# A change to a kernel

A Trainium2 kernel in raw Bass. Each change is traced through the code before it is run; then its result is given, and at the end why.

## The inputs

From the reference program:

~~~python
D_MODEL = 1024
BATCH = 1
SEQ = 256
DEPTH = 1
HEAD_DIM = 64
GRID_W = 64
NA_HEADS = 8
NA_KH_MAX = 8
NA_KW = 16
NA_QCB = NA_KW
NA_SPAN = 2 * NA_KW
SW_HEADS = 8
SW_KV_HEADS = 2
SW_WINDOW = 128
SW_BLOCK = 128
T5_BUCKETS = 32
T5_MAX_DIST = 128
FFN_HIDDEN = -(-8 * D_MODEL // (3 * 256)) * 256
A_W = NA_HEADS * HEAD_DIM
B_QW = SW_HEADS * HEAD_DIM
B_KVW = SW_KV_HEADS * HEAD_DIM
IN_WIDTHS = [A_W, A_W, A_W, B_QW, B_KVW, B_KVW, D_MODEL, D_MODEL]
IN_WIDTH = sum(IN_WIDTHS)
IN_SPLITS = list(np.cumsum(IN_WIDTHS)[:-1])
RMS_EPS = 1e-6
NEG_INF = -1e30
CHUNK = 64
MIX_WIDTH = D_MODEL
RET_WIDTH = MIX_WIDTH // 2
RWKV_WIDTH = MIX_WIDTH - RET_WIDTH
RET_HEADS = 4
RET_HEAD_DIM = RET_WIDTH // RET_HEADS
RWKV_HEAD_DIM = 64
RWKV_HEADS = RWKV_WIDTH // RWKV_HEAD_DIM
DECAY_LORA = 64
AAA_LORA = 64
GATE_LORA = 128
RWKV_COLS = 3 * RWKV_WIDTH + DECAY_LORA + AAA_LORA + GATE_LORA
IN_COLS = 4 * RET_WIDTH + RWKV_COLS
N_GROUPS = 4
EXPERTS_PER_GROUP = 8
TOP_K = 2
def setup_inputs(seed=0):
    out = dict(first_inputs(seed))
    for name, value in second_inputs(seed + 1).items():
        if name != "x":
            out[name + "_2"] = value
    return out
def setup_inputs(seed=0):
    import zlib
    import numpy as np
    out = dict(_drawn_inputs(seed))
    spreads = {}
    factors = {'q_norm_a': 3.502,
     'k_norm_a': 3.23,
     'q_norm_b': 4.144,
     'k_norm_b': 4.974,
     'sink_b': 6.514,
     't5_table': 3.097,
     'ret_gn_gain_2': 3.738,
     'rwkv_k_k_2': 3.939,
     'rwkv_gn_gain_2': 7.001,
     'norm2_gain_2': 2.877,
     'b_route_group_2': 8.0,
     'b_route_expert_2': 3.577,
     'final_norm_gain_2': 2.852}
    for name, (base, spread) in spreads.items():
        noise = np.random.default_rng([zlib.crc32(name.encode()), seed]).standard_normal(out[name].shape)
        drawn = base * np.exp(spread * noise) if base else spread * noise
        out[name] = __import__('jax').numpy.asarray(drawn.astype(out[name].dtype))
    for name, factor in factors.items():
        out[name] = (out[name] * factor).astype(out[name].dtype)
    return out
~~~

## The kernel

This version passes the check below. Parts that the changes do not touch are left out, as marked.

~~~python
from contextlib import ExitStack
import numpy as np
import concourse.bass as bass
from concourse import mybir
F32 = mybir.dt.float32
F32R = mybir.dt.float32r
I32 = mybir.dt.int32
ALU = mybir.AluOpType
ACT = mybir.ActivationFunctionType
AX = mybir.AxisListType.X
P = 128
T = 256
NT = T // P
D = 1024
DK = D // P
HD = 64
GRID_W = 64
# ... lines 18 to 41 left out
NSLOT = 3
# ... lines 43 to 59 left out
CHUNK = 2048
# ... lines 61 to 76 left out
COLS = layout(("norm0", 8), ("norm1", 8), ("norm2", 8), ("norm3", 8), ("qa", 1), ("ka", 1), ("qb", 1), ("kb", 1),
# ... lines 78 to 82 left out
        lo, hi = CST[name]
# ... lines 84 to 278 left out
def build(nc, A, out):
# ... lines 280 to 289 left out
    with ExitStack() as ctx:
        def sb(name, shape, dt=F32):
            return ctx.enter_context(nc.sbuf_tensor(name, shape, dt))
        def sem(name):
            return ctx.enter_context(nc.semaphore(name))
# ... lines 295 to 305 left out
        featT, featR = sb_rounded("featT", [P, DK, T])
        featL, featLR = sb_rounded("featL", [P, DK, T])
# ... lines 308 to 310 left out
        cols = sb("cols", [P, COLS["end"]])
# ... lines 312 to 317 left out
        gain3 = sb("gain3", [P, DK])
# ... lines 319 to 329 left out
        def piece(lo, *shape, of=None):
            n = int(np.prod(shape))
            return area({"v": (lo, lo + n)}, "v", *shape, of=of)
# ... lines 333 to 335 left out
        def colp(name, k=None):
            lo, hi = COLS[name]
            return cols[:, lo:hi] if k is None else cols[:, lo + k:lo + k + 1]
# ... lines 339 to 348 left out
        kdup = piece(L1["prob"][0] + 1024, NT, 2, P)
# ... lines 350 to 364 left out
        router_in = piece(W_SPARE[0], DK, T)
        ffn_v = piece(LF["end"] + 2 * CHUNK, DK, T)
        ffn_both = nc.alloc_sbuf_tensor_at("ffn_in_rounded", [P, 2, DK, T], F32R, offset=arena_at + 4 * (LF["end"] + CHUNK))
        ffn_parts = [ffn_both[:, n] for n in range(2)]
        M0 = LM["M"][0]
        mslot = lambda n: piece(M0 + 1024 * n, 4, T)
        fT = area(LM, "fT", FTC, 257)
        f_r, f_k, f_v = (fT[:, 4 * n:4 * n + 4, 1:257] for n in range(3))
        At, Bt = (piece(LM["RT"][0] + 1024 * n, 4, T) for n in range(2))
        natl = {w: piece(LM["N"][0] + 1024 * n, NT, 512) for n, w in enumerate("ABKV")}
# ... lines 375 to 377 left out
        retn = piece(M0 + 7 * 1024, NT, 2048)
        rqT, rkT = (piece(M0 + n * 1024, 4, T) for n in (11, 6))
        rsc = (mslot(3), piece(M0 + 5 * 1024, 4, P))
        AdT, Ad, o16T, o32T, X, P2, P2T = (piece(M0 + 1024 * n, NT, 8, CH) for n in (0, 1, 2, 3, 12, 13, 11))
        P4T, P4, P8T, TT, Z = AdT, Ad, P2, P2T, Ad
        AakT, ArbT, ArkT = AdT, P2, Ad
        Qn = piece(M0 + 1024 * 2, NT, 512)
        WT = piece(M0 + 1024 * 3, 4, T)
        Un = piece(M0 + 1024 * 12, NT, 2, 256)
        gnat = piece(M0, NT, 512)
        ynat, ytmp = natl["A"], natl["B"]
        S = [xn[:, c // 2, 512 + 256 * (c % 2):768 + 256 * (c % 2)].rearrange("p (i v) -> p i v", v=64) for c in range(NCH)]
        centred = piece(LM["gap"][0], P)
        PC = sb("PC", [P, 4, NCH])
        quad = [piece(QUAD * n, EG, 4 * 512) for n in range(NQ)]
# ... lines 393 to 397 left out
        xg = featL[:, 0:4, :].rearrange("p a b -> p (a b)").rearrange("p (k s) -> p k s", k=DK)
# ... lines 399 to 410 left out
        def held(at, j, lo):
            if at < NQ + 2:
                return quad[at][j][:, lo:lo + 512]
            for part in SPLIT[j]:
                if lo < part.shape[1]:
                    return part[:, lo:lo + 512]
                lo -= part.shape[1]
# ... lines 418 to 423 left out
        lg, one1, one2 = (rt[:, lo:lo + 80].rearrange("p (t g e) -> p t g e", t=NT, g=5) for lo in (192, 272, 352))
        oh1, oh2 = (rt[:, lo:lo + 64].rearrange("p (t e) -> p t e", t=NT) for lo in (432, 496))
        m1, m2, cm = (rt[:, lo:lo + 10] for lo in (560, 570, 580))
        e4 = rt[:, 590:598].rearrange("p (t g) -> p t g", t=NT)
        e2, gp, w1, w2 = (rt[:, 598 + 2 * n:600 + 2 * n] for n in range(4))
        x_in = [sem(f"x_in{t}") for t in range(NT)]
        ident_in = sem("ident_in")
        params_in = sem("params_in")
        later_in = sem("later_in")
        junk_ready = sem("junk_ready")
        rpb_copied = sem("rpb_copied")
        biasA_in = sem("biasA_in")
        t5_in = sem("t5_in")
# ... lines 437 to 440 left out
        gain3_in = sem("gain3_in")
        down0_filled = sem("down0_filled")
        gt_second_filled = sem("gt_second_filled")
# ... lines 444 to 450 stand in the diff
        hi_ready = sem("hi_ready")
        lo_ready = sem("lo_ready")
        feat_hi = sem("feat_hi")
# ... lines 454 to 496 left out
        quad_in = [[sem(f"quad_in{n}_{k}") for k in range(4)] for n in range(NQ + 1)]
# ... lines 498 to 528 left out
        RPB = rpb.shape[1]
        rpb_copies = nc.dram_tensor("rpb_copies", (8, GRID_W, RPB), F32, kind="Internal").ap()
# ... lines 531 to 533 left out
        units, uname = [], {}
        def unit(name, *parts):
            uname[name] = len(units)
            units.append(parts)
        w_in, w_in2 = A["w_in"], A["w_in_2"]
        for u in range(9):
            lo = 512 * u if u < 4 else (2048 if u == 4 else NQKV + 512 * (u - 5))
            n = 256 if u == 4 else 512
            unit(("p1", u), (0, DK, n, kxn(w_in, lo, n)))
        unit(("br", 0), (0, 4, D, kxn(A["w_branch_a"], 0, D)))
        unit(("br", 1), (0, 4, D, kxn(A["w_branch_b"], 0, D)))
        for n in range(2):
            unit(("wo", n), (0, DK, 512, kxn(A["w_out"], 512 * n, 512)))
        for u in range(FFK // 2):
            unit(("ffn", u), (0, DK, 256, kxn(A["w_gate"], 256 * u, 256)),
                 (2048, DK, 256, kxn(A["w_up"], 256 * u, 256)))
# ... lines 550 to 552 left out
        unit(("rw", 3), (0, DK, 256, kxn(w_in2, 2048 + 1536, 256)))
        for u in (1, 0, 2):
            unit(("rw", u), (0, DK, 512, kxn(w_in2, 2048 + 512 * u, 512)))
        for u in range(4):
            unit(("p2", u), (0, DK, 512, kxn(w_in2, 512 * u, 512)))
        unit(("wo2", 0), (0, DK, 512, kxn(A["w_out_2"], 0, 512)))
        unit(("wo2", 1), (0, DK, 256, kxn(A["w_out_2"], 512, 256)), (2048, DK, 256, kxn(A["w_out_2"], 768, 256)))
        loads_so_far, unit_level = [0] * NSLOT, []
# ... lines 561 to 580 left out
        def wview(name, part=0, of=None):
            n = uname[name]
            off, k, w, _ = units[n][part]
# ... lines 584 to 632 left out
        before, taken = [], {}
        for g, (_, _, hi) in enumerate(chunks):
            before.append(taken.get(hi))
            taken[hi] = g
        def hi_view(g):
            _, view, hi = chunks[g]
            view, rounded, high = view(arena), view(ring_r), hi_r[hi]
            k, n = view.shape[1], view.shape[2]
            step = hi[1] - hi[0]
            if step == CHUNK // 2:
                return high[:].rearrange("p (k n) -> p k n", k=k), view, rounded
            high = high[:].rearrange("p (a r) -> p a r", a=2)[:, :, 0:CHUNK // 2].rearrange("p a (k n) -> p a k n", n=n)
            return [high] + [w.rearrange("p (a k) n -> p a k n", a=2) for w in (view, rounded)]
        def hi_cols(g, k, lo, n):
            _, view, hi = chunks[g]
            at_ = k * view(arena).shape[2] + lo
            at_ = hi[at_ // (CHUNK // 2)] - hi[0] + at_ % (CHUNK // 2)
            return hi_r[hi][:, at_:at_ + n]
        def lo_cols(g, k, lo, n):
            return chunks[g][1](ring_r)[:, k, lo:lo + n]
        def wait_chunk_read(eng, g):
            if chunk_last[g] and chunk_last[g][0] == "half":
                eng.wait_ge(half_read, chunk_last[g][1] + 1)
# ... lines 656 to 660 left out
        def wait_split(eng, g):
            eng.wait_ge(lo_ready, g + 1)
# ... lines 663 to 721 left out
        GATHERS = ((6, (0, 1)), (5, (2, 3)), (7, (4, 5, 6, 7)))
# ... lines 723 to 726 left out
        def _(sp):
            for t in range(NT):
                nc.sync.dma_start(x[:, t, :], A["x"][t * P:(t + 1) * P, :]).then_inc(x_in[t], 16)
            for n, parts in enumerate(units):
                if n >= NSLOT:
                    old = names[n - NSLOT]
                    if old in last_fill:
                        wait_filled(sp, *last_fill[old])
                    else:
# ... lines 736 to 744 stand in the diff
            def load_quad(r, pair, q, read=None, pieces=range(4)):
                gp, q6 = q // QUADS_PER_GROUP, q % QUADS_PER_GROUP
                kind, half = ("gate", "up", "down")[q6 // 2], q6 % 2
                e0 = pair * (2 * EG) + gp * EG
# ... lines 749 to 758 left out
            def first_load(at, j, *steps, lo=0, hi=4):
# ... lines 760 to 762 left out
                for n, part in enumerate(first_parts(at, j)):
                    if lo <= n < hi:
                        if steps:
                            wait_filled(sp, *steps[n])
                        nc.sync.dma_start(part, w[:, col:col + part.shape[1]]).then_inc(quad_in[at][j], 16)
                    col += part.shape[1]
# ... lines 769 to 841 left out
            for part, (t, n) in enumerate(((0, 1), (0, 0), (1, 0))):
                sp.wait_ge(out_ready, part + 1)
                cols_ = slice(512 * n, 512 * n + 512)
                nc.sync.dma_start(out[t * P:(t + 1) * P, cols_], xn[:, t, cols_]).then_inc(out_done, 16)
# ... lines 846 to 856 stand in the diff
                    src = bass.AP(tensor=rpb_copies.tensor, offset=h * GRID_W * RPB + (5 - half) * 31 + 15,
                                  ap=[[RPB - 1, GRID_W], [31, 6], [1, GRID_W]])
                    nc.gpsimd.dma_start(biasA[64 * half:64 * half + 64, h], src).then_inc(biasA_in, 16)
# ... lines 860 to 865 stand in the diff
                steps[0] += 1
                pool.wait_ge(share_step, steps[0])
            ptt = nc.gpsimd.tensor_tensor
            pool.wait_ge(share_ready, 1)
# ... lines 870 to 877 left out
        def _(pe):
# ... lines 879 to 889 left out
            def mm_halves(o, lhs, rhs, start, stop):
                for r in (slice(0, 64), slice(64, 128)):
# ... lines 892 to 898 left out
                end(ins)
            def idle(n):
                for _ in range(n):
                    mm(psum[:, 7, 0:P], late[:, 0:P], late[:, 0:P], start=True, stop=True)
# ... lines 903 to 910 stand in the diff
                def ready():
                    for key in written:
                        wait_emptied(pe, *key)
                transposes(("nt", n, j), [x[:, t, (2 * j + k) * P:(2 * j + k + 1) * P] for k in range(2) for t in range(NT)],
# ... lines 915 to 928 left out
            def project_tile(b, g, t, ks=range(DK), fresh=None):
                for k in ks:
                    ins = mm3(b[:, t, :], [f[:, k, t * P:(t + 1) * P] for f in (featR, featLR)],
                              [part(g, k, 0, 256) for part in (hi_cols, lo_cols)], k == 0 if fresh is None else fresh and k == ks[0],
                              k == DK - 1)
# ... lines 934 to 941 left out
            def project_half(b, name, c, t):
                g = chunk_of[name, c]
                for k in range(4):
                    ins = mm3(b, [f[:, 4 * c + k, t * P:(t + 1) * P] for f in (featR, featLR)],
                              [part(g, k, 0, 512) for part in (hi_cols, lo_cols)], c + k == 0, (c, k) == (1, 3))
                return ins
            def project_late(b, name, c, t, low):
                g = chunk_of[name, c]
                tile = lambda f, k: f[:, 4 * c + k, t * P:(t + 1) * P]
                for k in range(4):
                    if low:
                        ins = mm(b, tile(featR, k), lo_cols(g, k, 0, 512), start=False, stop=(c, k) == (1, 3), skip_group_check=True)
                    else:
                        ins = mm(b, tile(featR, k), hi_cols(g, k, 0, 512), start=c + k == 0, stop=False, skip_group_check=True)
                        ins = mm(b, tile(featLR, k), hi_cols(g, k, 0, 512), start=False, stop=False, skip_group_check=True)
                return ins
            def late_unit(name):
                banks = [begin(*name, t) for t in range(NT)]
                for c in range(2):
                    pe.wait_ge(hi_ready, chunk_of[name, c] + 1)
# ... lines 962 to 968 left out
                    if c == 0:
                        ins.then_inc(half_read, 1)
            def tokens_late(key, name, c):
# ... lines 972 to 974 left out
                pe.wait_ge(hi_ready, g + 1)
                for t in range(NT):
                    for k in range(DK):
                        mm(b[:, t, :], tile(featR, k, t), hi_cols(g, k, 0, 256), start=t + k == 0, stop=False, skip_group_check=True)
                        mm(b[:, t, :], tile(featLR, k, t), hi_cols(g, k, 0, 256), start=False, stop=False, skip_group_check=True)
                wait_split(pe, g)
                for t in range(NT):
                    for k in range(DK):
                        ins = mm(b[:, t, :], tile(featR, k, t), lo_cols(g, k, 0, 256), start=False, stop=k == DK - 1,
                                 skip_group_check=True)
# ... lines 985 to 993 stand in the diff
                def high(c, t):
                    pe.wait_ge(feat_hi, 2 * c + t + 1)
# ... lines 996 to 1010 stand in the diff
                    cross(1, t)
                wait_split(pe, chunk_of[name, 1])
                for t in range(NT):
                    end(part(1, t, featR, lo_cols, stop=True))
            def project_unit(name):
                banks = [begin(*name, t) for t in range(NT)]
                for c in range(2):
# ... lines 1018 to 1022 left out
                    if c == 0:
                        ins.then_inc(half_read, 1)
            def features_both(key, name, c, lows=None, between=None):
# ... lines 1026 to 1028 left out
                for ks in (range(DK),) if lows is None else (range(0, 6), range(6, DK)):
                    for f in range(2):
                        for k in ks:
                            if between and (f, k) == (0, DK // 2):
# ... lines 1033 to 1035 left out
                            mm(banks[f].rearrange("p (s t) -> p s t", s=2), hi_cols(g, k, P * f, P), ffn_both[:, :, k, :],
                               start=k == 0, stop=k == DK - 1, skip_group_check=True)
                            ins = mm(banks[f][:, 0:T], lo_cols(g, k, P * f, P), ffn_parts[0][:, k, :], start=False,
                                     stop=k == DK - 1, skip_group_check=True)
                        if ks[-1] == DK - 1:
                            end(ins)
            def features(key, name, c, feats, lows=None):
# ... lines 1043 to 1045 left out
                for ks in (range(DK),) if lows is None else (range(0, 6), range(6, DK)):
                    for f in range(2):
                        for k in ks:
                            if lows is not None and f == 0 and k % 2 == 0:
                                pe.wait_ge(feat_lo, lows + k // 2 + 1)
                            ins = mm3(b[:, f, :], [part(g, k, P * f, P) for part in (hi_cols, lo_cols)],
                                      [r[:, k, :] for r in feats], k == 0 and (f == 0 or lows is None), k == DK - 1)
                end(ins)
            def row_unit(c, lows=None, highs=None, between=None):
                b = begin("rw", c).rearrange("p (f t) -> p f t", f=2)
                g = chunk_of[("rw", c // 2), c % 2]
                def part(f, k, w, r, stop=False):
                    return mm(b[:, f, :], w(g, k, P * f, P), r[:, k, :], start=(f, k) == (0, 0) and w is hi_cols and r is featR,
                              stop=stop, skip_group_check=True)
                def low(j):
                    pe.wait_ge(feat_lo, lows + j + 1)
                    for f in range(2):
                        for k in (2 * j, 2 * j + 1):
                            ins = part(f, k, hi_cols, featLR, k == DK - 1)
                    return ins
                pe.wait_ge(hi_ready, g + 1)
                if lows is None:
                    for f in range(2):
                        for k in range(DK):
                            if between and (f, k) == (1, DK // 2):
                                between()
                            part(f, k, hi_cols, featR)
                            part(f, k, hi_cols, featLR)
                    wait_split(pe, g)
                    for f in range(2):
                        for k in range(DK):
                            ins = part(f, k, lo_cols, featR, k == DK - 1)
                else:
                    wait_split(pe, g)
                    for j in range(4):
                        pe.wait_ge(feat_hi, highs + j + 1)
                        for f in range(2):
                            for k in (2 * j, 2 * j + 1):
                                part(f, k, hi_cols, featR)
                                part(f, k, lo_cols, featR)
                        if j:
                            low(j - 1)
# ... lines 1088 to 1097 stand in the diff
                    s = ("qa", "ka", "qb", "kb").index(name)
                    for t in range(NT):
                        if name == "kb":
                            src = [kdup[:, t, kv, :] for kv in range(2)]
                        else:
                            src = [nat[:, t, offs[name] + P * k:offs[name] + P * (k + 1)] for k in range(4)]
                        transposes(("qkT", name, t), src, lambda: pe.wait_ge(qk_ready, 2 * s + t + 1))
# ... lines 1105 to 1122 left out
            def scores(i):
# ... lines 1124 to 1127 left out
                for pair in range(2):
                    for par in range(2):
                        rows_ = slice(64 * par, 64 * par + 64)
# ... lines 1131 to 1175 left out
            for br in range(2):
                if br == 1:
                    turn_out(1, 1)
                for n in range(2):
                    g = chunk_of[("br", br), n]
                    wait_split(pe, g)
                    for t in range(NT):
                        b = begin("br", br, n, t)
                        wait_emptied(pe, "oT", br, t)
                        for k in range(4):
                            ins = mm3(b, [f[:, 4 * br + k, t * P:(t + 1) * P] for f in (featR, featLR)],
                                      [part(g, k, 0, 512) for part in (hi_cols, lo_cols)], k == 0, k == 3)
# ... lines 1188 to 1195 left out
            for t in range(NT):
                wait_emptied(pe, "yT", t, 0)
                project_tile(b, g, t, range(DK // 2), fresh=t == 0)
            turn_y(1, 1, last_T)
            for t in range(NT):
                wait_emptied(pe, "yT", t, 1)
                ins = project_tile(b, g, t, range(DK // 2, DK), fresh=False)
# ... lines 1203 to 1230 left out
            def lora_up(name, lo, sem_, src):
# ... lines 1232 to 1274 left out
            src = {"A": At, "B": BhT, "K": KhT, "V": f_v}
# ... lines 1276 to 1601 left out
            def moe_group(r, pair, gp, final=False):
# ... lines 1603 to 1607 left out
                def gather(step):
                    bank_, ks = GATHERS[step]
# ... lines 1610 to 1704 left out
        def _(act):
# ... lines 1706 to 1717 left out
            def root(lo, n, d, k):
                n_roots[0] += 1
                act.wait_ge(var_ready, n_roots[0])
                s = st[:, lo:lo + n]
# ... lines 1722 to 1737 stand in the diff
                fn(high[:, 2 * j:2 * j + 2, :], low[:, 2 * j:2 * j + 2, :], ACT.Copy).then_inc(feat_hi, 1)
            def spread_tiles(n):
                for t in range(NT):
                    wait_filled(act, "rb", n, t)
                    empty(fn(inv_rows[:, t * P:(t + 1) * P], bank("rb", n, t)[:, 0:P], ACT.Copy), "rb", n, t)
            def spread(n):
                wait_filled(act, "rb", n)
                empty(fn(inv_rows, bank("rb", n)[:, 0:T], ACT.Copy), "rb", n)
            def high_features(*places):
                for h, t in places:
                    wait_emptied(act, "nt", 0, t, h)
                    fn(featR[:, 4 * h:4 * h + 4, t * P:(t + 1) * P],
                       featL[:, 4 * h:4 * h + 4, t * P:(t + 1) * P], ACT.Copy).then_inc(feat_hi, 1)
            ident_lo, ident_hi = CST["ident"]
            soon_lo, soon_hi = CST["ones"][0], CST["wina"][1]
            def later_parameters():
                for lo, hi in ((ident_hi, soon_lo), (soon_hi, CST["end"])):
                    nc.scalar.dma_start(cst[:, lo:hi], A["cst"][:, lo:hi]).then_inc(later_in, 16)
                nc.scalar.dma_start(lora, A["lora"]).then_inc(later_in, 16)
                nc.scalar.dma_start(gup, A["gup"]).then_inc(later_in, 16)
                nc.scalar.dma_start(wr[:], A["wr"].rearrange("(k p) n -> p k n", p=P)).then_inc(later_in, 16)
            nc.scalar.dma_start(cst[:, ident_lo:ident_hi], A["cst"][:, ident_lo:ident_hi]).then_inc(ident_in, 16)
# ... lines 1760 to 1769 stand in the diff
            nc.scalar.dma_start(cst[:, soon_lo:soon_hi], A["cst"][:, soon_lo:soon_hi]).then_inc(params_in, 16)
            nc.scalar.dma_start(rows[:], A["rows"].to_broadcast([P, ROWS["end"]])).then_inc(params_in, 16)
            high_part(2)
            high_part(3)
            dsts = {"qa": qaT, "ka": kaT, "qb": qbT, "kb": kbT}
            def qk_moved(*names):
                for name in names:
                    nk = 2 if name == "kb" else 4
                    for t in range(NT):
                        wait_filled(act, "qkT", name, t)
                        empty(fn(dsts[name][:, :, t * P:(t + 1) * P],
                                 bank("qkT", name, t)[:, 0:nk * P].rearrange("p (k q) -> p k q", k=nk),
                                 ACT.Copy, scale=colp(name)), "qkT", name, t)
            act.wait_ge(ident_in, 32)
            for n in range(9):
                u, c = n // 2, n % 2
                if n == 8:
                    qk_moved("qa", "ka")
                    high_part(9)
                if n + 4 < 9 and c == 0:
                    high_part(n + 4)
                wait_filled(act, "p1", u, c)
                if n + 4 < 9 and c == 1:
                    high_part(n + 4)
                if u == 4:
                    empty(fn(nat[:, :, 2048:2304], bank("p1", 4, 0).rearrange("p (t n) -> p t n", t=NT), ACT.Copy), "p1", 4, 0)
                else:
                    empty(fn(nat[:, c, 512 * u:512 * u + 512], bank("p1", u, c), ACT.Copy), "p1", u, c)
                if n == 7:
                    wait_filled(act, "t5")
                    empty(fn(tb_sb, bank("t5")[:, 0:REL], ACT.Copy), "t5")
# ... lines 1801 to 1804 left out
            def high_moved(*key):
                h, t = key[1:] if key[0] == "oT" else (key[2], key[1])
                wait_filled(act, *key)
                fn(featR[:, 4 * h:4 * h + 4, t * P:(t + 1) * P],
                   bank(*key).rearrange("p (k q) -> p k q", k=4), ACT.Copy).then_inc(feat_hi, 1)
# ... lines 1810 to 1814 left out
            high_part(first["p1", 5] + 1)
            root(*QK_SUMS[1], HD, 0)
            for i in range(9):
                if i >= 1:
                    wait_filled(act, "PT", i - 1, 0)
                    empty(fn(probT[:, 2 * ((i - 1) % 2)].rearrange("p a k q -> p (a k q)"), bank("PT", i - 1, 0), ACT.Copy),
                          "PT", i - 1, 0)
                if i < 8:
# ... lines 1823 to 1836 left out
                    ins = fn(sig[:, :, 256 * i:256 * i + 256], bank("p1", u, c).rearrange("p (t n) -> p t n", t=NT), ACT.Copy)
# ... lines 1838 to 1840 left out
                    high_part(first["p1", 5] + i + 2)
# ... lines 1842 to 1844 left out
            high_part(first["br", 0] + 2, ("S", 7, 1))
            high_part(first["br", 0] + 3, ("PT", 7, 1))
            high_moved("oT", 1, 1)
            gates(1)
            for n in range(2):
                high_part(first["wo", 0] + n)
# ... lines 1851 to 1853 left out
            for n in range(2, 4):
                high_part(first["wo", 0] + n)
            high_resid(1, 0)
            high_part(first["ffn", 0])
            high_resid(1, 1)
            high_part(first["ffn", 0] + 1)
# ... lines 1860 to 1862 left out
            for n in range(2, 4):
                high_part(first["ffn", 0] + n)
            spread_tiles(1)
            for u in range(FFK // 2):
# ... lines 1867 to 1869 left out
                fn(silu_t[:, u % 2, :].rearrange("p (f t) -> p f t", f=2), bank_pair("gate", u)[:, :, 1], ACT.Copy)\
                    .then_inc(cross_copied, 1)
                high_part(first["ffn", 0] + 2 * u + 4)
# ... lines 1873 to 1875 left out
                fn(hTl[:, 2 * u:2 * u + 2, :], bank_pair("up", u)[:, :, 1], ACT.Copy).then_inc(cross_copied, 1)
                high_part(first["ffn", 0] + 2 * u + 5)
                act.wait_ge(h_scaled, u + 1)
                fn(hT_parts[0][:, 2 * u:2 * u + 2, :], hTl[:, 2 * u:2 * u + 2, :], ACT.Copy).then_inc(hT_hi, 1)
            fn(warm[:], eps_col[:, 0:1], ACT.Sqrt)
            for g in range(first["down", 0] + 4, first["rw", 3] + 1):
                high_part(g)
            for j in range(4):
                high_resid(2, j)
            high_part(first["rw", 3] + 1)
            squares(2, lambda t: wait_emptied(act, "down", t, 1), warmed=True)
            high_part(first["rw", 3] + 2)
            spread(2)
            for n, c in enumerate(RW_ORDER):
                high_part(first["rw", 3] + n + 3)
# ... lines 1891 to 1957 left out
            for par in range(2):
                wait_filled(act, "mat", "AT", par)
                fn(o32T[:, :, 4 * par:4 * par + 4, :], bank("mat", "AT", par).rearrange("p (t i q) -> p t i q", t=NT, i=4),
                   ACT.Copy).then_inc(at_copied, 1)
# ... lines 1962 to 1990 left out
            for c in range(NCH):
# ... lines 1992 to 1996 left out
                empty(fn(Un[r, c // 2, 1, :], bank("U", c, 1)[r, 0:256], ACT.Copy), "U", c, 1)
            root(48, RW_H, 64, 2)
            y_moved(1)
            high_part(first["wo2", 0] + 2, ("Y", 1, 1))
# ... lines 2001 to 2003 left out
            high_part(first["wo2", 0] + 3)
            fn(warm[:], eps_col[:, 0:1], ACT.Sqrt)
            wait_emptied(act, "wo2", 1, 0)
            for t in range(NT):
                part = st[:, 14 + t:15 + t]
                a.link(fn(xn[:, t, 0:768], x[:, t, 0:768], ACT.Square, accum_out=part))
                a.link(fn(part, part, ACT.Identity, scale=1.0 / D, bias=eps_col[:, 0:1]))
# ... lines 2011 to 2015 left out
            for t in range(NT):
                wait_emptied(act, "logit", t)
                fn(xn[:, t, :].rearrange("p (k q) -> p k q", k=DK), x[:, t, :].rearrange("p (q k) -> p k q", k=DK), ACT.Copy,
# ... lines 2019 to 2024 left out
            def moe_group(r, pair, gp):
# ... lines 2026 to 2030 left out
                fn(hhT.rearrange("p k s -> p (k s)"), psum[:, MB[7], :], ACT.Copy).then_inc(hT_ready, 1)
                act.wait_ge(down0_filled, n + 1)
                fn(dd[:, 0, :], psum[:, MB[4], :], ACT.Copy).then_inc(d0_ready, 1)
# ... lines 2034 to 2040 left out
            with act.If(most > CAP):
                with act.Fori(1, ROUNDS) as r:
                    with act.If(most > r * CAP):
                        moe_round(r)
                        act.wait_ge(scattered, r * (4 * NG) + (4 + 4 * NG))
                        fn(st[:, 12:13], eps_col[:, 0:1], ACT.Copy)
# ... lines 2047 to 2058 left out
            fn(y, y, ACT.Copy, scale=st[:, 9:10]).then_inc(out_ready_act, 1)
# ... lines 2060 to 2062 left out
        def _(dve):
# ... lines 2064 to 2095 left out
            def resid_low(n, j):
                highs[0] += 1
                dve.wait_ge(feat_hi, highs[0])
                v_, high, low = (ffn_v, *ffn_parts) if n == 1 else (featL, featR, featLR)
                cols_ = slice(2 * j, 2 * j + 2)
                tt(low[:, cols_, :], v_[:, cols_, :], high[:, cols_, :].bitcast(F32), ALU.subtract).then_inc(feat_lo, 1)
            highs = [0]
            def low_part(g):
                dve.wait_ge(hi_ready, g + 1)
# ... lines 2105 to 2123 stand in the diff
                dve.wait_ge(feat_hi, highs[0])
                empty(tt(featLR[:, 4 * h:4 * h + 4, t * P:(t + 1) * P], bank(*key).rearrange("p (k q) -> p k q", k=4),
                         featR[:, 4 * h:4 * h + 4, t * P:(t + 1) * P].bitcast(F32), ALU.subtract), *key)
# ... lines 2127 to 2136 stand in the diff
            def softmax_in(i):
                br, t, g = i // 4, i // 2 % 2, i % 2
                for par in range(2):
                    wait_filled(dve, "S", i, par)
# ... lines 2141 to 2152 left out
                    if br:
                        sk = row("sink")[:, 4 * g + par:4 * g + par + 3:2]
                        link(tt(m, m, sk, ALU.max))
                        link(tt(esink[:, k:k + 2], sk, m, ALU.subtract))
                    ts(m, m, -1.0, None, ALU.mult).then_inc(max_ready, 1)
            tmp = area(L1, "probT", 4, 512)[:, 0:2, :]
            for units_, (s_lo, s_n), lows in zip((((0, 0, 8), (1, 512, 8)), ((3, 1536, 8), (4, 2048, 2))), QK_SUMS, ((6, 7), ())):
                at = s_lo
                sums_of = []
                for u, lo, H in units_:
# ... lines 2163 to 2169 left out
                    if at < s_lo + s_n:
                        link(ins)
                        for g in lows or (9,):
                            low_part(g)
# ... lines 2174 to 2184 left out
                if lows:
                    low_part(8)
# ... lines 2187 to 2208 left out
            for i in range(9):
                if i == 4:
                    dve.wait_ge(biasB_in, 16)
                if i < 8:
                    if i:
                        softmax_in(i)
                    low_part(first["p1", 5] + i + 1)
                if i >= 1:
                    weighted(i - 1)
            low_part(first["br", 0] + 1)
            for br in range(2):
                if br == 1:
                    low_moved("oT", 1, 1)
                    low_part(first["br", 0] + 3)
                for n in range(2):
# ... lines 2224 to 2233 left out
                    if br and n == 0:
                        low_part(first["wo", 0])
                    elif br:
                        for t in range(NT):
                            low_moved("yT", t, 1)
                        low_part(first["wo", 0] + 1)
                    elif n == 0:
                        low_part(first["br", 0] + 2)
            low_part(first["wo", 0] + 2)
# ... lines 2243 to 2263 left out
            for u in range(FFK // 2):
# ... lines 2265 to 2279 left out
                tt(hT_parts[1][:, 2 * u:2 * u + 2, :], h, hT_parts[0][:, 2 * u:2 * u + 2, :].bitcast(F32), ALU.subtract).then_inc(hT_lo, 1)
# ... lines 2281 to 2320 left out
            tt(Le, Ls, sw, ALU.subtract).then_inc(scan_ready, 1)
# ... lines 2322 to 2329 left out
            for h in range(2):
                wait_filled(dve, "kn", h)
                ks = kk[:, 2 * h:2 * h + 2, :]
# ... lines 2333 to 2553 left out
            def moe_group(r, pair, gp_, final=False):
# ... lines 2555 to 2558 left out
                def gathered_part(step):
                    bank_, ks = GATHERS[step]
                    lo, nk = ks[0], len(ks)
                    dve.wait_ge(gathered, 3 * n + step + 1)
                    tt(xg[:, lo:lo + nk, :], psum[:, MB[bank_], 0:P * nk].rearrange("p (k s) -> p k s", k=nk),
                       bc(gain3[:, lo:lo + nk], P), ALU.mult).then_inc(xg_ready, 1)
# ... lines 2565 to 2601 left out
            dve.wait_ge(gain3_in, 16 * 8)
# ... lines 2603 to 2637 left out
def kernel(**inputs):
# ... lines 2639 to 2666 left out
    A = {k: nc.dram_tensor(f"in_{k}", a.shape, F32, kind="ExternalInput").ap() for k, a in arrays.items()}
# ... lines 2668 to 2671 left out
~~~

## The check

Each version is built for the chip and then run in the instruction-level simulator with its race detector on. The run must end, and the outputs must be finite and agree with the reference within bounds. A version can fail by a data race, a semaphore race, a deadlock, NaN or inf, wrong values, a read of memory that it has not written, or a refusal by the build. The simulator fills memory that was never written with NaN and refuses most reads of bytes that still belong to an earlier tile.

## Change 1, to the kernel above

~~~diff
--- before.py
+++ after.py
@@ -444,7 +444,9 @@
         gt_second_ready = sem("gt_second_ready")
         quarters_ready = sem("quarters_ready")
         scatter_opened = sem("scatter_opened")
-        first_in = sem("first_in")
+        first_in = [sem(f"first_in{n}") for n in range(2)]
+        first_hi = sem("first_hi")
+        first_lo = sem("first_lo")
         slot_in = [sem(f"slot_in{n}") for n in range(NSLOT)]
         down_read = sem("down_read")
         half_read = sem("half_read")
@@ -736,9 +738,8 @@
                         sp.wait_ge(down_read, 2 * old[1] + 2)
                 if n == 0:
                     off, k, w, src = parts[0]
-                    for h in range(2):
-                        ks = slice(k // 2 * h, k // 2 * (h + 1))
-                        nc.sync.dma_start(piece(off, k, w)[:, ks, :], src[:, ks, :]).then_inc((first_in, slot_in[0])[h], 16)
+                    for ks, landed in ((slice(0, 2), first_in[0]), (slice(2, 4), first_in[1]), (slice(4, 8), slot_in[0])):
+                        nc.sync.dma_start(piece(off, k, w)[:, ks, :], src[:, ks, :]).then_inc(landed, 16)
                     continue
                 for off, k, w, src in parts:
                     nc.sync.dma_start(piece((n % NSLOT) * SLOT + off, k, w), src).then_inc(slot_in[n % NSLOT], 16)
@@ -846,11 +847,6 @@
             sp.wait_ge(out_done, 16 * 2 * NT)
         @block.gpsimd
         def _(pool):
-            lo = COLS["norm3"][0]
-            for a in range(8):
-                nc.gpsimd.dma_start(gain3[16 * a:16 * a + 16, :],
-                                    A["cols"][:, lo + a:lo + a + 1].rearrange("(b k) a -> b (k a)", k=DK),
-                                    allow_slow_non_contiguous=True).then_inc(gain3_in, 16)
             pool.wait_ge(rpb_copied, 16)
             for h in range(8):
                 for half in range(2):
@@ -860,6 +856,11 @@
             pool.wait_ge(t5_stored, 16)
             src = bass.AP(tensor=t5_copies.tensor, offset=P - 1, ap=[[REL - 1, P], [P * REL, 8], [1, EXT]])
             nc.gpsimd.dma_start(biasB, src).then_inc(biasB_in, 16)
+            lo = COLS["norm3"][0]
+            for a in range(8):
+                nc.gpsimd.dma_start(gain3[16 * a:16 * a + 16, :],
+                                    A["cols"][:, lo + a:lo + a + 1].rearrange("(b k) a -> b (k a)", k=DK),
+                                    allow_slow_non_contiguous=True).then_inc(gain3_in, 16)
             steps = [0]
             def link(ins):
                 ins.then_inc(share_step, 1)
@@ -903,8 +904,6 @@
             def norm_T():
                 for h in range(2):
                     for t in range(NT):
-                        if (h, t) == (0, 1):
-                            idle(5)
                         transposes(("nt", 0, t, h), [xn[:, t, (4 * h + k) * P:(4 * h + k + 1) * P] for k in range(4)],
                                    lambda: pe.wait_ge(xn_ready, t + 1))
             def resid_T(n, j, *written):
@@ -985,9 +984,9 @@
                 end(ins)
             def first_unit(name):
                 banks = [begin(*name, t) for t in range(NT)]
-                def part(c, t, f, w, start=False, stop=False):
+                def part(c, t, f, w, ks=range(4), start=False, stop=False):
                     g = chunk_of[name, c]
-                    for k in range(4):
+                    for k in ks:
                         ins = mm(banks[t], f[:, 4 * c + k, t * P:(t + 1) * P], w(g, k, 0, 512), start=start and k == 0,
                                  stop=stop and k == 3, skip_group_check=True)
                     return ins
@@ -996,15 +995,21 @@
                     part(c, t, featR, hi_cols, start=c == 0)
                 def cross(c, t):
                     pe.wait_ge(feat_lo, 2 * c + t + 1)
-                    part(c, t, featLR, hi_cols)
+                    return part(c, t, featLR, hi_cols)
+                pe.wait_ge(first_hi, 1)
+                pe.wait_ge(feat_hi, 1)
+                part(0, 0, featR, hi_cols, range(2), start=True)
                 pe.wait_ge(hi_ready, chunk_of[name, 0] + 1)
-                high(0, 0)
+                part(0, 0, featR, hi_cols, range(2, 4))
                 cross(0, 0)
                 high(0, 1)
+                pe.wait_ge(first_lo, 1)
+                for t in range(NT):
+                    part(0, t, featR, lo_cols, range(2))
                 wait_split(pe, chunk_of[name, 0])
-                part(0, 0, featR, lo_cols)
-                cross(0, 1)
-                part(0, 1, featR, lo_cols).then_inc(half_read, 1)
+                for t in range(NT):
+                    part(0, t, featR, lo_cols, range(2, 4))
+                cross(0, 1).then_inc(half_read, 1)
                 pe.wait_ge(hi_ready, chunk_of[name, 1] + 1)
                 for t in range(NT):
                     high(1, t)
@@ -1088,10 +1093,9 @@
                     ins = low(3)
                 end(ins)
             pe.wait_ge(junk_ready, 1)
-            idle(30)
-            pe.wait_ge(ident_in, 32)
+            idle(19)
+            pe.wait_ge(ident_in, 16)
             norm_T()
-            idle(10)
             offs = {"qa": 0, "ka": 512, "qb": 1536}
             def turn_qk(*names):
                 for name in names:
@@ -1722,16 +1726,18 @@
                 fn(s, s, ACT.Sqrt, scale=1.0 / d, bias=eps_col[:, k:k + 1]).then_inc(root_ready, 1)
             def high_part(g, *also):
                 name = chunks[g][0]
-                if g == 0:
-                    act.wait_ge(first_in, 16)
-                else:
-                    act.wait_ge(slot_in[uname[name] % NSLOT], unit_level[uname[name]])
+                act.wait_ge(slot_in[uname[name] % NSLOT], unit_level[uname[name]])
                 if before[g] is not None:
                     wait_chunk_read(act, before[g])
                 for key in also:
                     wait_filled(act, *key)
                 high, view, _ = hi_view(g)
                 fn(high, view, ACT.Copy).then_inc(hi_ready, 1)
+            def first_high(n, made):
+                high, view, _ = hi_view(0)
+                ks = slice(2 * n, 2 * n + 2)
+                act.wait_ge(first_in[n], 16)
+                fn(high[:, ks, :], view[:, ks, :], ACT.Copy).then_inc(made, 1)
             def high_resid(n, j):
                 wait_emptied(act, "nt", n, j)
                 low, high = (ffn_v, ffn_parts[0]) if n == 1 else (featL, featR)
@@ -1760,10 +1766,12 @@
             nc.scalar.dma_start(cols[:], A["cols"]).then_inc(ident_in, 16)
             act.wait_ge(eps_ready, 3)
             squares(0, lambda t: act.wait_ge(x_in[t], 16))
+            first_high(0, first_hi)
             high_features((0, 0))
-            high_part(0)
-            high_features((0, 1), (1, 0), (1, 1))
+            first_high(1, hi_ready)
+            high_features((0, 1), (1, 0))
             high_part(1)
+            high_features((1, 1))
             nc.scalar.dma_start(t5b[:], A["t5"]).then_inc(t5_in, 16)
             nc.scalar.dma_start(onehot, A["onehot"]).then_inc(t5_in, 16)
             nc.scalar.dma_start(rpb_copies, rpb.unsqueeze(1).to_broadcast([8, GRID_W, RPB])).then_inc(rpb_copied, 16)
@@ -2105,19 +2113,33 @@
                 high, view, low = hi_view(g)
                 tt(low, view, high.bitcast(F32), ALU.subtract).then_inc(lo_ready, 1)
             def norm_T():
-                places = [(t, h) for h in range(2) for t in range(NT)]
                 view = lambda f, t, h: f[:, 4 * h:4 * h + 4, t * P:(t + 1) * P]
-                for t, h in places:
+                def moved(h, t):
                     wait_filled(dve, "nt", 0, t, h)
                     gain = bc(colp("norm0")[:, 4 * h:4 * h + 4], P)
                     empty(tt(view(featL, t, h), bank("nt", 0, t, h).rearrange("p (k q) -> p k q", k=4), gain, ALU.mult),
                           "nt", 0, t, h)
-                for t, h in places:
-                    if (t, h) == places[1]:
-                        low_part(0)
+                def low(h, t):
                     highs[0] += 1
                     dve.wait_ge(feat_hi, highs[0])
                     tt(view(featLR, t, h), view(featL, t, h), view(featR, t, h).bitcast(F32), ALU.subtract).then_inc(feat_lo, 1)
+                def first_low(n, before, made):
+                    high, view_, part = hi_view(0)
+                    ks = slice(2 * n, 2 * n + 2)
+                    dve.wait_ge(before, 1)
+                    tt(part[:, ks, :], view_[:, ks, :], high[:, ks, :].bitcast(F32), ALU.subtract).then_inc(made, 1)
+                dve.wait_ge(ident_in, 32)
+                moved(0, 0)
+                moved(0, 1)
+                low(0, 0)
+                first_low(0, first_hi, first_lo)
+                first_low(1, hi_ready, lo_ready)
+                low(0, 1)
+                moved(1, 0)
+                moved(1, 1)
+                low(1, 0)
+                low_part(1)
+                low(1, 1)
             def low_moved(*key):
                 h, t = key[1:] if key[0] == "oT" else (key[2], key[1])
                 highs[0] += 1
@@ -2127,10 +2149,9 @@
             for k, e in enumerate((EPS, 1e-5, 64e-5)):
                 nc.vector.memset(eps_col[:, k:k + 1], e).then_inc(eps_ready, 1)
             nc.vector.memset(late[:, 0:P], 1.0).then_inc(junk_ready, 1)
-            dve.wait_ge(ident_in, 32)
             norm()
             norm_T()
-            for g in range(1, 6):
+            for g in range(2, 6):
                 low_part(g)
             dve.wait_ge(t5_in, 32)
             nc.vector.tensor_copy(t5w.rearrange("p (h r) -> p h r", h=8), bc(t5b[:], 16)).then_inc(t5w_ready, 1)
~~~

### Trace

1. The hunks in order.
   - Semaphores: `first_in` becomes a list of two; `first_hi` and `first_lo` are new.
   - SP load of unit 0: three DMAs by k (0:2, 2:4, 4:8) on `first_in[0]`, `first_in[1]`, `slot_in[0]`.
   - Pool: the eight `gain3` DMAs move after the `biasB` DMA.
   - PE `norm_T`: `idle(5)` is dropped.
   - PE `first_unit`: `part` takes `ks`; chunk 0 is multiplied in two k halves, with `half_read` moved to `cross(0, 1)`.
   - PE start: `idle(30)` becomes 19, `ident_in` is awaited at 16 instead of 32, and `idle(10)` goes.
   - ACT: `high_part` loses its g == 0 branch, `first_high` is added, and the opening order changes.
   - DVE: `norm_T` is rewritten with `first_low`; its `ident_in` wait of 32 moves from before `norm()` into `norm_T`; the later loop starts at 2.

2. SP load. Unit 0 is `(0, DK, 512, ...)`, so k is 8 and the slices cover 0–1, 2–3 and 4–7 once each. `slot_in[0]` still receives one 16 from unit 0, so its later levels do not move. Each early piece has its own semaphore, so a wait for 16 on `first_in[n]` means that piece has landed. This place is sound.

3. ACT `first_high`. Trip n = 0 waits `first_in[0]`, copies `ks` 0:2 and increments `first_hi` to 1. Trip n = 1 waits `first_in[1]`, copies 2:4 and increments `hi_ready` to 1. Then `high_part(1)` makes it 2, and `high_part(2)` makes it 3. Was the `before[0]` wait lost? `taken` is empty at g = 0, so `before[0]` is None and nothing is lost. Indexing `high[:, ks, :]` needs the three-dimensional return of `hi_view(0)`; the lines that choose `hi` for chunk 0 are left out, so that shape is not settled here.

4. DVE in-place split. `first_low(0, first_hi, first_lo)` writes ring bytes k 0–1 from the same bytes minus the high part. ACT's read of them ends before `first_hi` reaches 1. `first_low(1, hi_ready, lo_ready)` waits `hi_ready` 1, which follows ACT's copy of k 2–3. DMA 4:8 touches other bytes. `lo_ready` becomes 1, then 2 by `low_part(1)`, then 3 from `range(2, 6)`. `wait_split(pe, 0)` and `wait_split(pe, 1)` therefore find the right level.

5. Could the interleaving deadlock? PE fills nt in order (h,t) = (0,0), (0,1), (1,0), (1,1). DVE does `moved(0, 0)`, `moved(0, 1)`, then `low(0, 0)`, which needs `feat_hi` 1. ACT's `high_features((0, 0))` needs only the first emptying. ACT then does `first_high(1)`, feature (0,1), and blocks on (1,0) until DVE reaches `moved(1, 0)`. Before that DVE needs `first_hi` 1, `hi_ready` 1 and `feat_hi` 2, all issued earlier by ACT. `low(1, 0)` needs `feat_hi` 3, supplied after `moved(1, 0)`. `low_part(1)` needs `hi_ready` 2, from `high_part(1)`, which waits only for the load. `low(1, 1)` needs `feat_hi` 4, and `moved(1, 1)` has already run. The chain has no cycle.

6. PE `first_unit`. Bank of t = 0: `part(0, 0, featR, hi_cols, range(2), start=True)` starts at k = 0 only; k 2–3 follow without start; `cross(0, 0)` waits `feat_lo` 1. Bank of t = 1 starts in `high(0, 1)`. The low product for k 0–1 waits `first_lo`, for k 2–3 `lo_ready` 1. The calls in `high` and at the end pass `start=` and `stop=` by keyword, so inserting `ks` shifts nothing. `half_read` sits on the last chunk-0 matmul, and the skill's TensorE page says matmuls complete in program order, so it covers the earlier reads too. The sums keep the same terms.

7. Pool `gain3`. Its consumer waits `dve.wait_ge(gain3_in, 16 * 8)`, the full total of eight DMAs, so the later issue affects time only. The removed idles write bank 7 from `late`, and `junk_ready` still precedes the remaining `idle(19)`; no dependency travelled through them.

8. DVE's moved wait. `colp("norm0")` is first read in the printed code in `moved`, after `dve.wait_ge(ident_in, 32)`. The body of `norm()` is left out. The removed wait did one more thing: it held `norm()`, and so `xn_ready`, until both DMAs on `ident_in` had landed. PE's transposes wait `xn_ready`, so PE formerly had that order twice over. Now neither remains.

9. PE's `pe.wait_ge(ident_in, 16)`. The incrementers are consecutive on the ACT queue: `nc.scalar.dma_start(cst[:, ident_lo:ident_hi], ...).then_inc(ident_in, 16)` and `nc.scalar.dma_start(cols[:], A["cols"]).then_inc(ident_in, 16)`. No wait stands between them in the printed lines, so both are in flight. Which increments can make 16? Sixteen from the identity; sixteen from `cols`; or a mixture such as 10 + 6.

10. Does issue order on one queue close it? The skill's DMA page says completion is not FIFO per issuing engine, and that two in-flight DMAs sharing one semaphore can satisfy an intermediate wait before the first has landed. A total of 32 was unambiguous; 16 is not.

11. Does another wait on PE protect the identity? The first transposes wait `xn_ready`. That comes from DVE's `norm()`, fed by ACT's `squares(0, ...)` after `x_in[t]` and `eps_ready`. ACT issues the two DMAs without waiting for them. DVE's own wait of 32 falls after `norm()`, in `norm_T`, and cannot complete anything PE has already waited for. ACT's 32 wait is later still. So nothing else orders the identity's arrival before the transposes.

12. The consequence has two faces. The wait itself is ambiguous, which is a semaphore race on every schedule. The unordered read of `cst` by the transposes against the DMA's write is the data race that follows. The wait is reached first on PE, before any transpose reads the identity. On a favourable arrival order the values would be right.

13. Weighing. The new split of chunk 0 is ordered by `first_in`, `first_hi`, `first_lo`, `hi_ready` and `lo_ready`, with only the shape of chunk 0's high buffer unseen. The fault that the printed lines carry is `pe.wait_ge(ident_in, 16)`, with two unordered 16-increment DMAs on one semaphore and the former backing wait removed. The forecast is that the version fails on that semaphore race, ahead of the possible data race on the identity.

Verdict before the run: it fails with a semaphore race (chance of passing: 14 in 100).

### Result

The version failed with a semaphore race.

~~~text
SemaphoreRace: PE (I-1215) waits for semaphore $102 ident_in >= 16, which can be met by Activation (I-7328) (incremented it to 16) and also by Activation (I-7329) (incremented it to 32): on hardware the wait may pass after either.
~~~

## Trying a fix

Step 9 found it: PE I-1215 is `pe.wait_ge(ident_in, 16)`; Activation I-7328 and I-7329 are likely the identity and `cols` loads, which raise $102 to 16 and 32. The identity needs its own semaphore; `cols_in` takes the other load, and both 32 waits split.

~~~diff
--- before.py
+++ after.py
@@ -429,4 +429,5 @@
         x_in = [sem(f"x_in{t}") for t in range(NT)]
         ident_in = sem("ident_in")
+        cols_in = sem("cols_in")
         params_in = sem("params_in")
         later_in = sem("later_in")
@@ -1764,5 +1765,5 @@
                 nc.scalar.dma_start(wr[:], A["wr"].rearrange("(k p) n -> p k n", p=P)).then_inc(later_in, 16)
             nc.scalar.dma_start(cst[:, ident_lo:ident_hi], A["cst"][:, ident_lo:ident_hi]).then_inc(ident_in, 16)
-            nc.scalar.dma_start(cols[:], A["cols"]).then_inc(ident_in, 16)
+            nc.scalar.dma_start(cols[:], A["cols"]).then_inc(cols_in, 16)
             act.wait_ge(eps_ready, 3)
             squares(0, lambda t: act.wait_ge(x_in[t], 16))
@@ -1789,5 +1790,6 @@
                                  bank("qkT", name, t)[:, 0:nk * P].rearrange("p (k q) -> p k q", k=nk),
                                  ACT.Copy, scale=colp(name)), "qkT", name, t)
-            act.wait_ge(ident_in, 32)
+            act.wait_ge(ident_in, 16)
+            act.wait_ge(cols_in, 16)
             for n in range(9):
                 u, c = n // 2, n % 2
@@ -2129,5 +2131,6 @@
                     dve.wait_ge(before, 1)
                     tt(part[:, ks, :], view_[:, ks, :], high[:, ks, :].bitcast(F32), ALU.subtract).then_inc(made, 1)
-                dve.wait_ge(ident_in, 32)
+                dve.wait_ge(ident_in, 16)
+                dve.wait_ge(cols_in, 16)
                 moved(0, 0)
                 moved(0, 1)
~~~

Sixteen on `ident_in` now has one source, so PE may wait for the identity alone, while ACT and DVE still wait for both loads. One more semaphore is taken, and a left-out wait for 32 on `ident_in` would now hang, which the printed waits make unlikely. A left-out read of `cols` in `norm()`, or another layout of chunk 0's high buffer, could still show as a second fault. A pass is likelier. Chance of passing: 82 in 100.

The patched version passed the check.

The pass confirms that PE can start on the identity alone while ACT and DVE wait for both loads; the patched version was not run on a chip. The patch cures the fault and gives up no part of the change. ACT's wait for `ident_in` 16 keeps the old order and may be more than ACT needs. The hang named in the forecast, a guess at left-out lines, did not occur.

## Why change 1 failed

An increment that a wait for at least a count did not count is harmless when it is ordered after the wait, or after the increments counted; the `cols` load's was neither. The Trainium skill's DMA page adds that completion is not FIFO per issuing engine. Before the change PE waited for the full 32, and so did DVE ahead of `norm()`. On a chip PE's transposes could read the identity before all of it has landed.

The trace in hindsight. The forecast was right. Steps 9 and 10 decided it and hold; step 11 holds too, since nothing else in the printed lines orders the identity's arrival before the transposes.

Step 3 left the shape of `hi_view(0)` open, and step 8 the body of `norm()`. The patched version passed with `first_high` and the DVE order unchanged, which settles both for the simulator. Step 12's data race on the identity was not reported in the failing run, and the patched version passed with the race detector on.

To carry over. Where a wait asks for less than its semaphore can reach, list every increment of that semaphore. Each one that the wait does not count, and that could also meet it in place of one that it counts, must be ordered after the wait, or after the increments that it counts. Where one is not, order it so, wait for the full total, or give the increment that is needed a semaphore of its own.
